# A change to a kernel

A Trainium2 kernel in Tile. Each change is traced through the code before it is run; then its result is given, and at the end why.

## The inputs

From the reference program:

~~~python
D_MODEL = 1024
BATCH = 1
SEQ = 512
DEPTH = 2
CHUNK = 64
N_MIXERS = 2
N_LAYERS_A = (DEPTH + 1) // 2
N_LAYERS_B = DEPTH // 2
A_HEADS = 8
A_HEAD_DIM = 64
A_V_DIM = 2 * A_HEAD_DIM
Q_BLOCK = 128
T5_BUCKETS = 32
T5_MAX_DIST = 1024
B_HEADS = 16
B_HEAD_DIM = D_MODEL // B_HEADS
LEFT_CHUNKS = 8
BAND = (LEFT_CHUNKS + 1) * CHUNK
MAX_REL = 256
N_EXPERTS = 16
N_GROUPS = 4
E_PER_GROUP = N_EXPERTS // N_GROUPS
TOPK_GROUPS = 1
TOP_K = 2
D_FF_EXPERT = 512
NORM_EPS = 1e-6
NEG_INF = -1e30
kernel_name = "hybrid_diffattn_chunkattn_grouped_moe"
_drawn_inputs = setup_inputs
def setup_inputs(seed: int = 0) -> dict:
    key = jax.random.key(seed)
    ks = jax.random.split(key, 24)
    D, F, E = D_MODEL, D_FF_EXPERT, N_EXPERTS
    nrm = lambda k, shape, s: jax.random.normal(k, shape, jnp.float32) * s
    gain = lambda k, shape: 1.0 + 0.02 * jax.random.normal(k, shape, jnp.float32)
    return {
        "x": nrm(ks[0], (BATCH, SEQ, D), 1.0),
        "c": nrm(ks[1], (BATCH, D), 1.0),
        "ada_w": nrm(ks[2], (DEPTH, D, 6 * D), 0.5 * D ** -0.5),
        "ada_b": nrm(ks[3], (DEPTH, 6 * D), 0.01),
        "norm_mix_g": gain(ks[4], (DEPTH, D)),
        "norm_ffn_g": gain(ks[5], (DEPTH, D)),
        "t5_bias": nrm(ks[6], (T5_BUCKETS, A_HEADS), 0.2),
        "a_w_qkv": nrm(ks[7], (N_LAYERS_A, D, 3 * D), D ** -0.5),
        "a_q_gain": gain(ks[8], (N_LAYERS_A, A_HEAD_DIM)),
        "a_k_gain": gain(ks[9], (N_LAYERS_A, A_HEAD_DIM)),
        "a_lambda": nrm(ks[10], (N_LAYERS_A, 4, A_HEAD_DIM), 0.1),
        "a_subln_g": gain(ks[11], (N_LAYERS_A, A_V_DIM)),
        "a_w_o": nrm(ks[12], (N_LAYERS_A, D, D), D ** -0.5),
        "b_w_qkv": nrm(ks[13], (N_LAYERS_B, D, 3 * D), D ** -0.5),
        "b_q_gain": gain(ks[14], (N_LAYERS_B, B_HEAD_DIM)),
        "b_k_gain": gain(ks[15], (N_LAYERS_B, B_HEAD_DIM)),
        "b_rel_bias": nrm(ks[16], (N_LAYERS_B, B_HEADS, 2 * MAX_REL + 1), 0.2),
        "b_w_o": nrm(ks[17], (N_LAYERS_B, D, D), D ** -0.5),
        "router_w": nrm(ks[18], (D, E), D ** -0.5),
        "router_bias": nrm(ks[19], (E,), 0.01),
        "moe_w_gate": nrm(ks[20], (DEPTH, E, D, F), D ** -0.5),
        "moe_w_up": nrm(ks[21], (DEPTH, E, D, F), D ** -0.5),
        "moe_w_down": nrm(ks[22], (DEPTH, E, F, D), F ** -0.5),
    }
def setup_inputs(seed=0):
    import zlib
    import numpy as np
    out = dict(_drawn_inputs(seed))
    spreads = {}
    factors = {'norm_mix_g': 4.612,
     'a_q_gain': 7.605,
     'a_k_gain': 5.93,
     'a_subln_g': 3.519,
     'b_q_gain': 8.0,
     'b_k_gain': 8.0,
     'b_rel_bias': 4.97}
    for name, (base, spread) in spreads.items():
        noise = np.random.default_rng([zlib.crc32(name.encode()), seed]).standard_normal(out[name].shape)
        drawn = base * np.exp(spread * noise) if base else spread * noise
        out[name] = __import__('jax').numpy.asarray(drawn.astype(out[name].dtype))
    for name, factor in factors.items():
        out[name] = (out[name] * factor).astype(out[name].dtype)
    return out
~~~

## The kernel

This version passes the check below. Parts that the changes do not touch are left out, as marked.

~~~python
import math
from contextlib import ExitStack
from itertools import islice
import numpy as np
import concourse.bass as bass
import concourse.tile as tile
from concourse import mybir
from concourse._compat import with_exitstack
F32 = mybir.dt.float32
F32R = mybir.dt.float32r
BF = mybir.dt.bfloat16
F16 = mybir.dt.float16
I32 = mybir.dt.int32
AF = mybir.ActivationFunctionType
OP = mybir.AluOpType
AX = mybir.AxisListType
PSUM = bass.MemoryType.PSUM
DRAM = bass.MemoryType.DRAM
D = 1024
S = 512
NT = S // 128
NE = 16
FF = 512
EPS = 1e-6
# ... lines 25 to 31 stand in the diff
class Ring:
    def __init__(self, nc, pool, tag, bufs):
        self.nc, self.pool, self.tag, self.bufs = nc, pool, tag, bufs
        self.todo, self.ready, self.live = [], [], []
    def add(self, items):
        self.todo.extend(items)
        self.pump()
    def pump(self):
        while len(self.live) < self.bufs and self.todo:
            ap = self.todo[0]
# ... lines 42 to 45 left out
            self.todo.pop(0)
# ... lines 47 to 52 left out
    def take(self):
        return self.ready.pop(0)
    def done(self, t):
        for v in self.live:
            if v[0] is t:
                v[1] = True
        while self.live and self.live[0][1]:
            self.live.pop(0)
        self.pump()
def run_streams(streams):
    live = [[g, float(tot), 0.0] for g, tot in streams]
# ... lines 64 to 78 left out
):
    nc = tc.nc
    V, A, P, G = nc.vector, nc.scalar, nc.tensor, nc.gpsimd
    ctx.enter_context(tc.manual_schedule())
    const = ctx.enter_context(tc.tile_pool(name="const", bufs=1))
    small = ctx.enter_context(tc.tile_pool(name="small", bufs=3))
    dram = ctx.enter_context(tc.tile_pool(name="dram", bufs=1, space=DRAM))
    ringp = ctx.enter_context(tc.tile_pool(name="ring", bufs=1))
    psum = ctx.enter_context(tc.tile_pool(name="psum", bufs=1, space=PSUM))
    def bank(tag, bufs):
        return psum.tile([128, 512], F32, tag=tag, name=tag, bufs=bufs)
    def bc_row(ap, off, n):
        return bass.AP(tensor=ap.tensor, offset=ap.offset + off, ap=[[0, 128], [1, n]])
    def col(ap, off, p, n=1):
        return bass.AP(tensor=ap.tensor, offset=ap.offset + off, ap=[[n, p], [1, n]])
    def flip(b):
        v = b.rearrange("p (t i) -> p t i", i=128)
        return bass.AP(tensor=v.tensor, offset=v.offset + 127, ap=[list(v.ap[0]), list(v.ap[1]), [-1, 128]])
    bg, fin_bg = [], []
    def bg_step(n=1, q=None):
        for _ in range(n):
            v = q if q is not None else fin_bg or bg
            if v:
                v.pop(0)()
    def rsqrt1(s0, s1, out, eng=V):
# ... lines 104 to 121 left out
        G.tensor_scalar(m, src, scale, eps, op0=OP.mult, op1=OP.add)
        G.tensor_scalar(y.bitcast(I32), m.bitcast(I32), -0.5, float(0x5F3759DF), op0=OP.mult, op1=OP.add)
        for _ in range(3):
# ... lines 125 to 129 left out
    def rsqrt(n, src, scale, eps, later=None, out=None):
# ... lines 131 to 148 left out
    xs = const.tile([128, NT, D], F32)
# ... lines 150 to 153 left out
    A.activation(cth, ccol, AF.Exp, scale=-1.0)
    V.tensor_scalar(cth, cth, 1.0, None, op0=OP.add)
    V.reciprocal(cth, cth)
    V.tensor_mul(csil, ccol, cth)
    R_A = 3
    ring = Ring(nc, ringp, "ring", R_A)
    def ada_item(l, g, j):
        return [bass.AP(tensor=ada_w.tensor, offset=ada_w.offset + (l * D + j) * 6 * D + g * 2048,
                        ap=[[8 * 6 * D, 128], [2048, 1], [1, 2048]])]
    def ada_item0(h, i):
        return [bass.AP(tensor=ada_w.tensor, offset=ada_w.offset + j * 6 * D + h * 512,
                        ap=[[8 * 6 * D, 128], [D, 2], [1, 512]]) for j in (2 * i, 2 * i + 1)]
    def qkv_item(w, blk, q):
# ... lines 167 to 174 stand in the diff
    BLOCKS += [("wo", 0, q) for q in range(4)]
    ADA_SEQ = [(0, 1), (0, 2), (1, 0), (1, 1), (1, 2)]
    def w_at(l, n):
        return (1, 0)[l] if 1 <= n <= 11 else 0
    ada_list = [(l, g, j) for l, g in ADA_SEQ for j in range(8)]
    ada_after = ([0, 4, 4, 4, 4, 4, 3, 3, 2, 2, 2, 0, 0, 0, 0, 0], [0, 0, 1, 1, 1, 1, 1, 2, 1, 0, 0, 0, 0, 0, 0, 0])
    ADA_ENG = dict(zip(ADA_SEQ, [(), (0, 1, 3, 4, 6, 7), (0, 2, 4, 6), (0, 3, 6), (0, 1, 3, 4, 6, 7)]))
    def w_item(l, b):
        kind, i, q = b
        if kind == "qkv":
# ... lines 185 to 187 left out
    def mixer_items(l):
        items = []
        for n in range(len(BLOCKS)):
            new = [ada_item(*al.pop(0)) for _ in range(ada_after[l][n])]
# ... lines 192 to 195 left out
    ring.add([ada_item0(0, i) for i in range(4)] + [w_item(0, BLOCKS[0])] + [ada_item0(1, i) for i in range(4)]
             + mixer_items(0))
# ... lines 198 to 204 left out
        for nb in range(2):
            square(t, nb, bank("s", 2))
    jp = const.tile([128, 128], I32)
    G.iota(jp, pattern=[[1, 128]], base=0, channel_multiplier=-1)
    ident = const.tile([128, 128], F32)
    V.tensor_scalar(ident, jp, 0.0, None, op0=OP.is_equal)
    before = const.tile([128, 128], F16)
    V.tensor_scalar(before, jp, 0.0, None, op0=OP.is_gt)
# ... lines 213 to 217 left out
    G.iota(slot1, pattern=[[1, 128]], base=1, channel_multiplier=0,
           allow_small_or_imprecise_dtypes=True)
# ... lines 220 to 229 left out
    G.iota(seq, pattern=[[1, NE]], base=0, channel_multiplier=0, allow_small_or_imprecise_dtypes=True)
# ... lines 231 to 254 left out
    def gains(rws, lamb, lpr):
        V.tensor_copy(rw[:, :, :NE], rws)
        V.scalar_tensor_tensor(gain, qg[:, :, 0:1], 0.125, qg[:, :, 1:2], op0=OP.mult, op1=OP.mult)
        V.tensor_scalar(subg, subg, 1.0 - lambda_init, None, op0=OP.mult)
# ... lines 259 to 261 left out
        A.activation(lam2[:, 2:4], lam2[:, 0:2], AF.Exp)
        V.tensor_sub(nlam, lam2[:, 3:4], lam2[:, 2:3])
        V.tensor_scalar(nlam, nlam, -lambda_init, None, op0=OP.add)
    modd = dram.tile([2, 6 * D], F32, name="modd")
    rowsA = dram.tile([8, RELW], F32, name="rowsA")
    rowsB = dram.tile([16, RELW], F32, name="rowsB")
    wsp = ctx.enter_context(tc.tile_pool(name="wsp", bufs=4))
    def split_half(raw, k, scale=None, eng=V, later=None):
        s = slice(1024 * k, 1024 * k + 1024)
# ... lines 271 to 277 stand in the diff
        else:
            later.append(lambda: eng.tensor_sub(lo, raw[:, s], hi.bitcast(F32)))
        return hi, lo
    mod_ps, adap = {}, []
    mcol = const.tile([128, 2, 4, 8], F32)
    pe_bg = []
    def cols(l, mr, at):
        cb = bank("tr", 2)
        for j in range(4):
            P.transpose(cb[:, 128 * j:128 * j + 128], mr[:, j:512:4], ident)
        for i, h, q in at:
            s = slice(4 * h, 4 * h + 4)
            if i % 2:
                V.scalar_tensor_tensor(mcol[:, l, i, s], cb[:, 32 * q:512:128], 1.0, (gmix if i == 1 else gffn)[:, l, s],
                                       op0=OP.add, op1=OP.mult)
            else:
                V.tensor_copy(mcol[:, l, i, s], cb[:, 32 * q:512:128])
    def ada_start(l, g):
        if 1 not in mod_ps and l:
            b = adap[1].tile([128, NT, 256], F32, tag="g1", name="adab", bufs=1)
            mod_ps[1] = b[:, 0:2, :].rearrange("p a b -> p (a b)")
            G.memset(mod_ps[1], 0.0)
        if 1 not in mod_ps:
            mod_ps[1] = adap[0].tile([128, 512], F32, name="adab")
            mod_ps[2] = adap[0].tile([128, 512], F32, tag="p", name="moda", bufs=4)
            for b in mod_ps.values():
                V.memset(b, 0.0)
# ... lines 305 to 310 stand in the diff
    def ada_first(h, i):
        raw = ring.take()
        t = raw.rearrange("p (j n w) -> p j n w", j=2, n=2)
        if 0 not in mod_ps:
            mod_ps[0] = bank("ada", 1)
        o = [mod_ps[0][64 * h + 32 * n:64 * h + 32 * n + 32, :] for n in range(2)]
        for j in range(2):
            for n in range(2):
                P.matmul(o[n], csil[:, 2 * i + j:2 * i + j + 1].to_broadcast([128, 32]), t[:, j, n, :],
                         start=(i == 0 and j == 0), stop=(i == 3 and j == 1))
            for n in range(2 if i == 3 and j == 0 else 0):
                q = 64 * n + 32 * h
                P.matmul(o[n], ones_f[q:q + 1, :].to_broadcast([1, 32]), mod_ps[1][q:q + 1, :],
                         start=False, stop=False)
        ring.done(raw)
        if i == 3:
            s = slice(64 * h, 64 * h + 64)
# ... lines 328 to 332 left out
    def ada_sum(l, g, v, w, last):
        first = 0 not in mod_ps
        if first:
            mod_ps[0] = bank("ada", 1)
        for n in range(4):
            wn = w[:, 512 * n:512 * n + 512] if v is not ones_f else w[n // 2][:, 512 * (n % 2):512 * (n % 2) + 512]
            P.matmul(mod_ps[0][32 * n:32 * n + 32, :], v.to_broadcast([128, 32]), wn, start=first, stop=last)
        if last:
            ada_end(l, g)
    def ada_next(l, g, j, acc):
        if ada_tot:
            ada_tot.pop()()
        t = ring.take()
        ej = ADA_ENG[l, g]
        if j == 4:
            ada_start(l, g)
        if j not in ej:
            ada_sum(l, g, csil[:, j:j + 1], t, j == 7)
            ring.done(t)
            return
# ... lines 353 to 367 stand in the diff
        ada_tot.append(lambda: ada_sum(l, g, ones_f, acc, j == 7))
    ada_tot = []
    def ada_end(l, g):
# ... lines 371 to 376 stand in the diff
            pe_bg.append(lambda: G.dma_start(
                bass.AP(tensor=modd.tensor, offset=modd.offset + l * 6 * D + g * 2048 + n * 512,
                        ap=[[512, 2], [1, 512]]), mr[32 * n:32 * n + 64:32, :]))
    def keep_busy(n):
        b = bank("s", 2)
        for t in range(n):
            P.matmul(b, ident, xs[:, t % NT, 0:512], start=True, stop=True)
    first_low = []
    def first_parts():
        raw = ring.take()
        parts = [split_half(raw, k, later=first_low) for k in range(2)]
        first_low.append(lambda: ring.done(raw))
        return parts
    def mixer(l, on_half, on_x, before_tail, tail_side, first):
        stk, st = ExitStack(), ExitStack()
        attk = stk.enter_context(tc.tile_pool(name="attk", bufs=1))
        att = st.enter_context(tc.tile_pool(name="att", bufs=1))
# ... lines 394 to 398 left out
        htp = hst.enter_context(tc.tile_pool(name="htp", bufs=1, side="right"))
# ... lines 400 to 410 left out
        while first_low:
            first_low.pop(0)()
        if l == 0:
            v0, v1 = (att.tile([128, NT * 256], F32, tag="v", name="v", bufs=2) for _ in range(2))
            oh, t5s = v0[0:32, 0:RELW], v0[0:32, RELW:RELW + 8]
            ra, rbt = v1[0:8, 0:RELW], v1[32:48, 0:RELW]
            rws = v1[:, RELW:RELW + 8 * NE].rearrange("p (j e) -> p j e", e=NE)
# ... lines 418 to 421 left out
            raw = ring.take()
            first = [split_half(raw, 0, eng=V)]
            cols_first(0)
        state = {}
        def load_split(i):
            raws, parts = [], []
            def piece(k):
# ... lines 429 to 438 stand in the diff
        cur = first
        state["cur"] = load_split(1)
        acc = [bank("mm", 2), bank("mm", 2), bank("s", 2), bank("s", 2)]
        raw0 = att.tile([128, NT, 256], F32, tag="g1", name="raw0", bufs=1)
        def acc_j(j):
            wh, wl = cur[j // 4]
            w = slice(256 * (j % 4), 256 * (j % 4) + 256)
            for t in range(NT):
                for i, (a, b) in enumerate(((hT_hi, wh), (hT_lo, wh), (hT_hi, wl))):
                    P.matmul(acc[t][:, :256], a[:, j, 128 * t:128 * t + 128], b[:, w],
                             start=(j == 0 and i == 0), stop=(j == 7 and i == 2))
        def turn_j(j):
            b = bank("o", 1) if j in (2, 5) else bank("tr", 2)
            for t in range(NT):
                P.transpose(b[:, 128 * t:128 * t + 128], xn[t][:, 512 * (j // 4) + j % 4:512 * (j // 4) + 512:4], ident)
# ... lines 454 to 478 left out
        for v in steps_:
# ... lines 480 to 485 left out
            elif v >= 10:
# ... lines 487 to 489 left out
        for t in range(NT):
            A.activation(raw0[:, t, :], acc[t][:, :256], AF.Copy)
        if l == 0:
            gains(rws, lamb, lpr)
            for o, n in ((0, 512), (512, 128)):
                b = bank("o", 1)
                P.matmul(b[0:8, :n], t5s, oh[:, o:o + n], start=True, stop=True)
                V.tensor_copy(ra[:, o:o + n], b[0:8, :n])
            G.dma_start(rowsA, ra)
            V.tensor_copy(rbt[:, 0:256], rbt[:, 256:257].to_broadcast([16, 256]))
# ... lines 500 to 506 stand in the diff
        def load_T(p):
            if p > 7:
                return
            n = 1 if l == 0 else 2
            rows = rowsA if l == 0 else rowsB
            for i in range(n):
                t = att.tile([128, 512], F32, tag="T", name="T", bufs=2 + 2 * l)
                G.memset(t[64:128, 448:512], NEG)
                o = rows.offset + (n * p + i) * RELW + 1
                G.dma_start(t[0:64, :], bass.AP(tensor=rows.tensor, offset=o, ap=[[1, 64], [1, 512]]))
                G.dma_start(t[64:128, 0:448], bass.AP(tensor=rows.tensor, offset=o + 64, ap=[[1, 64], [1, 448]]))
                Tt[p, i] = t
        def post_qk(i, q, raw):
            sq = htp.tile([128, NT, 256], F32, tag="big", name="big", bufs=4)
            A.activation(sq, raw, AF.Square)
            ss = small.tile([128, 16], F32, tag="ss", name="ss")
            bg.extend([lambda: None] * 9)
            bg.append(lambda: V.tensor_reduce(ss, sq.rearrange("p t (h d) -> p (t h) d", d=64),
                                              axis=AX.X, op=OP.add))
            r = rsqrt(16, ss, 1.0 / 64, EPS, later=bg)
# ... lines 527 to 545 stand in the diff
            def tick():
                nonlocal n_y
                n_y += 1
                bg_step(3)
                if pe_bg and n_y in (3, 6, 9):
                    pe_bg.pop(0)()
                if side and n_y >= slots_[-len(side)] and n_y in slots_:
                    side.pop(0)()
            if kind == "qkv":
                raw = (att if i == 2 else htp).tile([128, NT, 256], F32, tag="v" if i == 2 else "big", name="raw",
                                                    bufs=2 if i == 2 else 4)
            for t in range(NT):
                ts_ = slice(128 * t, 128 * t + 128)
                if kind == "qkv":
                    ps = bank("mm", 2)
                    k = 0
                    for j in range(8):
                        hi, lo = parts[j // 4]
                        w = slice(256 * (j % 4), 256 * (j % 4) + 256)
                        for a, b in ((hT_hi, hi), (hT_lo, hi), (hT_hi, lo)):
                            P.matmul(ps[:, :256], a[:, j, ts_], b[:, w], start=(k == 0), stop=(k == 23))
                            k += 1
                            if k == 24:
                                A.activation(raw[:, t, :], ps[:, :256], AF.Copy)
                            if k % 8 == 0:
                                tick()
                                yield 870.0
                else:
                    ohi, olo = oT[q]
                    for nb in range(2):
# ... lines 576 to 585 stand in the diff
                            on_half(t, nb, ps)
                            bg_step(5)
                        tick()
                        yield 1300.0
                        if q == 3:
                            on_x(t, nb)
            while side:
                side.pop(0)()
            while pe_bg and kind == "wo":
                pe_bg.pop(0)()
            state["cur"] = nxt
            if kind == "wo":
                if q == 3:
                    on_x(NT, 0)
            elif i == 2:
                qkvT[q, 2] = raw
            else:
                post_qk(i, q, raw)
        def flush_post():
# ... lines 605 to 607 left out
            i, q, raw = state.pop("post")
            tiles = []
            for pr in range(2):
                hi, lo = (att.tile([128, S], F32R, tag=f"{'qk'[i]}T{n}", name=f"{'qk'[i]}T{n}", bufs=3 - i)
# ... lines 612 to 630 left out
        def att_stream(q):
            v = qkvT[q, 2]
            ohi, olo = oT[q] = o_tiles(q)
            ob = {}
            def scores(pr, qt):
# ... lines 636 to 646 left out
                for m in range(2):
                    T = Tt[2 * q + pr, 0 if l == 0 else m]
                    p = att.tile([128, 512], F32, tag="p", name="p", bufs=4)
                    V.tensor_tensor_reduce(out=p[:, :nk], in0=pst[m][:, :nk], in1=T[:, 512 - nk:],
                                           scale=-1.0, scalar=3e38, op0=OP.add, op1=OP.min,
# ... lines 652 to 702 left out
            def finish_a(pr):
# ... lines 704 to 706 left out
                on = att.tile([128, 4, 128], F32, tag="on", name="on", bufs=1)
# ... lines 708 to 714 left out
                for t in range(NT):
                    fin_bg.append(lambda t=t: V.scalar_tensor_tensor(
                        on[:, t, :], on[:, t, :], r4[:, t:t + 1], subg, op0=OP.mult, op1=OP.mult))
                return on
            def parts_o(ohi, olo, pr, b):
                oh_ = ohi[:, pr, :].rearrange("p (t i) -> p t i", i=128)
                A.activation(oh_, flip(b), AF.Copy)
                V.tensor_sub(olo[:, pr, :].rearrange("p (t i) -> p t i", i=128), flip(b), oh_.bitcast(F32))
            def finish_b(ohi, olo, pr, on):
                if on is None:
                    return
                bg_step(len(fin_bg), fin_bg)
                b = bank("tr", 2)
                for t in range(NT):
                    P.transpose(b[:, 128 * t:128 * t + 128], on[:, t, :], ident)
                parts_o(ohi, olo, pr, b)
# ... lines 731 to 737 stand in the diff
                    scored[i - 1] = pr, qt, weigh(pr, qt, pl, st_)
                if fin:
                    wait -= 1
                    if wait == 0:
                        finish_b(*fin)
                        fin = None
                if i - 3 in turned_:
                    pr, qt, pT = turned_.pop(i - 3)
                    values(pr, qt, pT)
                    if qt == NT - 1:
                        fin, wait = (ohi, olo, pr, finish_a(pr)), 3
                if i - 2 in scored:
                    pr, qt, pl = scored.pop(i - 2)
# ... lines 751 to 756 left out
                yield 1.0
            state["fin"] = fin
        def att_cost():
            return 11.0
        idx = {b: n for n, b in enumerate(BLOCKS)}
# ... lines 762 to 781 stand in the diff
            run_streams(streams)
            for _ in main:
                pass
            flush_post()
            if n == 4:
# ... lines 787 to 798 stand in the diff
        return 1 if u and u not in TWO else 0
    def weights_items(l, ids, expert):
        def src(w, v):
            return w[l, v:v + 1] if v < NS else w[l, bass.ds(expert(v), 1)]
        def gu(w, v, h):
            return lambda: (v < NS or "t" in ids) and [src(w, v).rearrange("o (h p j) f -> p (o h) j f", p=128, j=4)[:, h]]
        def dn(v, h):
            return lambda: (v < NS or "t" in ids) and [src(moe_w_down, v).rearrange("o (p h d) f -> p (o h) d f", p=128, h=2)[:, h]]
        it = []
        for u in range(NU + 1):
            up, down = [], []
            if u < NU:
                k = "raw" if u in TWO else "gu"
                up = [(k, gu(w, v, h)) for w in (moe_w_gate, moe_w_up) for h in range(2) for v in UNITS[u]]
            if u:
                down = [("gu" if h < n_split(u - 1) else "dn", dn(v, h)) for h in range(2) for v in UNITS[u - 1]]
# ... lines 815 to 818 left out
    first = None
    for l in range(2):
        tp, mst, rst = (ExitStack() for _ in range(3))
        hs = dram.tile([S, D], F32, name=f"hs{l}")
        xb = dram.tile([S, D], F32, name=f"xb{l}")
        srw = small.tile([128, NE], F32, tag="srw", name="srw", bufs=2)
# ... lines 825 to 836 stand in the diff
            if v not in rows_of:
                rows_of[v] = nc.values_load(ids["t"][0:1, v:v + 1], engines=[mybir.EngineType.SP], min_val=0, max_val=NE - 1)
            return rows_of[v]
        items = weights_items(l, ids, expert)
        pieces = list(items)
        def ring_of(w):
            return (ring, T["ring"], T.get("ring2"))[w]
        def pass_on():
            while pieces and pieces[0][0] == "dn":
                r = ring_of(pieces.pop(0)[2])
                down_q.append((r, r.take()))
        def split_next(eng=V, later=None):
            if open_:
                r, raw = open_.pop()
                split_q.append(split_half(raw, 1, eng=eng, later=later))
                if later is None:
                    r.done(raw)
                else:
                    later.append(lambda: r.done(raw))
                return
            pass_on()
            if pieces and pieces[0][0] == "gu":
                r = ring_of(pieces.pop(0)[2])
                raw = r.take()
                split_q.append(split_half(raw, 0, eng=eng, later=later))
                open_.append((r, raw))
        def raw_next():
            pass_on()
            k, _, w = pieces.pop(0)
# ... lines 866 to 868 left out
        def on_start():
            p = T["p"]
            T["rwa"] = p.tile([128, 8, 32], F32, name="rwa")
# ... lines 872 to 876 left out
        def on_half(t, nb, ps):
            A.activation(ps, xs[:, t, 512 * nb:512 * nb + 512], AF.Square, accum_out=T["ss"][:, t, nb:nb + 1])
        def on_cols(t, k):
            if k == 0:
                T["hT"] = T["p"].tile([128, 8, 128], F32, name="hTr", tag="hTr", bufs=1)
# ... lines 882 to 900 left out
        def on_router(t):
# ... lines 902 to 905 left out
            for j in range(8):
                P.matmul(T["lg"][32 * t:32 * t + 32, 0:128], T["rwa"][:, j, :], T["hT"][:, j, :],
                         start=(j == 0), stop=(j == 7))
        def on_x(t, nb):
            if t + nb == 0:
                on_start()
            elif nb:
# ... lines 913 to 915 left out
                T["keep"] = lambda: nc.sync.dma_start(xb[128 * t:128 * t + 128, :], xs[:, t, :])
                if t < NT - 1:
                    T.pop("keep")()
            elif t:
                on_cols(t - 1, 1)
                on_row(t - 1)
            if t == NT:
                on_router(NT - 1)
# ... lines 924 to 930 stand in the diff
        for _ in tail:
            pass
        lgb = bank("tr", 2)
        P.transpose(lgb[:, 0:128], T["lsb"], ident)
        keep_busy(5)
        sc = small.tile([128, NT, NE], F32, tag="sc", name="sc", bufs=1)
        E4 = [128, NT, NE]
        V.tensor_tensor(sc, lgb[:, 0:128].rearrange("p (t e) -> p t e", e=32)[:, :, :NE],
                        rstd[:, :, None].to_broadcast(E4), op=OP.mult)
        V.tensor_tensor(sc, sc, srw[:, None, :].to_broadcast(E4), op=OP.add)
        A.activation(sc, sc, AF.Exp, scale=-1.0)
        bg_step(len(late), late)
        tp.close()
        ast.close()
        rt = mst.enter_context(tc.tile_pool(name="route", bufs=1))
        g2 = rt.tile([128, D], F32, name="g2")
        sst = ExitStack()
        tmp = sst.enter_context(tc.tile_pool(name="tmp", bufs=1))
        V.tensor_scalar(sc, sc, 1.0, None, op0=OP.add)
# ... lines 950 to 982 left out
        V.tensor_scalar(top, rk, 2.0, None, op0=OP.is_lt)
# ... lines 984 to 995 left out
        idx = rt.tile([128, NU], I32, name="idx")
# ... lines 997 to 1019 left out
        def slots(u, i=True, w=True):
# ... lines 1021 to 1051 left out
        def scatter(ix, y, n=128):
            G.indirect_dma_start(out=xb, out_offset=bass.IndirectOffsetOnAxis(ap=ix[0:n], axis=0), in_=y[0:n],
                                 in_offset=None, bounds_check=S - 1, oob_is_err=False, compute_op=OP.add)
        slot_rows(0)
        slots(0, w=False)
        gather(0)
        sst.close()
        mp = mst.enter_context(tc.tile_pool(name="moe", bufs=1))
        b2 = bank("tr", 2)
        for t in range(NT):
            P.matmul(b2[:, 0:NE], ones_b, Mb[:, t, :], start=(t == 0), stop=(t == NT - 1))
        cnt = rt.tile([128, NE], F32, name="cnt")
        key = rt.tile([128, NE], F32, name="key")
        perm = rt.tile([128, NR, NR], F32, name="perm")
        place = rt.tile([128, NR], F32, name="place")
        less = rt.tile([128, NE], F32, name="less")
        flag = rt.tile([1, 1], I32, name="flag")
# ... lines 1069 to 1075 stand in the diff
        def places():
            V.tensor_copy(cnt, b2[:, 0:NE])
            V.scalar_tensor_tensor(key, cnt, -float(NE), seq, op0=OP.mult, op1=OP.add)
            sh = [128, NR, NR]
            k = key[:, NS:]
            V.tensor_tensor(perm, k[:, None, :].to_broadcast(sh), k[:, :, None].to_broadcast(sh), op=OP.is_lt)
            V.tensor_reduce(place, perm, axis=AX.X, op=OP.add)
            V.memset(less[:, 0:NS], 0.0)
            V.tensor_scalar(less[:, NS:], place, NL - 0.5, 64.0, op0=OP.is_gt, op1=OP.mult)
# ... lines 1085 to 1087 left out
        def order_experts():
            sh = [128, NR, NR]
            V.tensor_tensor(perm, seq[:, 0:NR, None].to_broadcast(sh), place[:, None, :].to_broadcast(sh), op=OP.is_equal)
# ... lines 1091 to 1119 left out
        def t_row(b, i, f):
            A.activation(f, b[:, 128 * (i % 4):128 * (i % 4) + 128], AF.Identity,
                         scale=mcol[:, l, 3, i:i + 1], bias=mcol[:, l, 2, i:i + 1])
        def t_parts(src, step=4):
            hi = mp.tile([128, 8, 128], F32R, tag="hgTh", name="hgTh")
            lo = mp.tile([128, 8, 128], F32R, tag="hgTl", name="hgTl")
# ... lines 1126 to 1182 left out
        def act2(t, u, pool):
            V.scalar_tensor_tensor(t, t, 0.5, u, op0=OP.mult, op1=OP.mult)
            return t
        def evac_y(w, banks, y):
            for nb in range(2):
                s = slice(512 * nb, 512 * nb + 512)
                V.scalar_tensor_tensor(y[:, s], banks[nb], w, g2[:, s], op0=OP.mult, op1=OP.mult)
            return y
        def overflow():
            cv = nc.values_load(flag[0:1, 0:1], min_val=-128, max_val=S)
            with tc.If(cv > 0):
                with tc.tile_pool(name="ovf", bufs=1) as op_:
                    gate_weights()
                    pe4 = op_.tile([128, NT], F32, name="pe4")
                    rm = op_.tile([128, 1], F32, name="rm")
                    ax4 = op_.tile([128, NT, 5], BF, name="ax4")
# ... lines 1199 to 1205 stand in the diff
                    G.memset(hgo, 0.0)
                    with tc.For_i(0, NE, 1) as ev:
                        V.tensor_copy(pe4, posm[:, :, bass.ds(ev, 1)])
                        V.tensor_scalar(rm, less[:, bass.ds(ev, 1)], -128.0, None, op0=OP.add)
                        V.tensor_scalar(pe4, pe4, rm, None, op0=OP.add)
                        V.tensor_copy(ax4, aux[:, :, bass.ds(ev, 1), :])
                        wsrc = [w[l, bass.ds(ev, 1)].rearrange("o (h p j) f -> p (o h) j f", p=128, j=4)
                                for w in (moe_w_gate, moe_w_up, moe_w_down)]
                        def piece(i, j, nb):
                            w = wbuf[(j + nb) % 2]
                            nc.sync.dma_start(w, wsrc[i][:, j // 4, j % 4, 512 * nb:512 * nb + 512])
                            return w
                        with tc.For_i(0, NT, 1):
# ... lines 1219 to 1228 left out
                            gb, ub = bank("mm", 2), bank("s", 2)
                            for i, bb in enumerate((gb, ub)):
                                for j in range(8):
                                    P.matmul(bb, hTo[:, j, :], piece(i, j, 0), start=(j == 0), stop=(j == 7))
                            heo = act2(act1(gb, mp, "hgTf", 1), ub, mp)
                            heTo = t_mid(heo, mp)
                            ob = [bank("o", 1), bank("ada", 1)]
                            for j in range(4):
                                for nb in range(2):
                                    P.matmul(ob[nb], heTo[:, j, :], piece(2, j, nb), start=(j == 0), stop=(j == 3))
                            scatter(ixo, evac_y(wso, ob, yo))
                            V.tensor_scalar(pe4, pe4, -128.0, None, op0=OP.add)
        def load_rows():
            for t in range(NT):
                nc.sync.dma_start(xs[:, t, :], xb[128 * t:128 * t + 128, :])
# ... lines 1244 to 1250 stand in the diff
                s = slice(512 * nb, 512 * nb + 512)
                V.scalar_tensor_tensor(y[:, s], banks[nb], wsl[:, e:e + 1], g2[:, s], op0=OP.mult, op1=OP.mult)
                A.activation(hi[:, s], y[:, s], AF.Copy)
                V.tensor_sub(lo[:, s], y[:, s], hi[:, s].bitcast(F32))
            ysplit[e] = (hi, lo)
        def combine(e, tiles):
            for c in tiles:
                t, nb = c
                if e == PAIR[0]:
                    n = TILES.index(c) // 2
                    cb[c] = bank(("mm", "s", "tr", "o" if c == TILES[6] else "ada")[n], 2 if n < 3 else 1)
                for k in range(2):
                    P.matmul(cb[c], spread[e][:, t, :], ysplit[e][k][:, 512 * nb:512 * nb + 512],
# ... lines 1264 to 1278 left out
        split_next(later=low)
        split_next(later=low)
# ... lines 1281 to 1283 left out
        slots(1, w=False)
# ... lines 1285 to 1290 left out
        for e in range(NU + 1):
# ... lines 1292 to 1305 left out
            if e:
                f = t_mid(he.pop(e - 1), mp)
                heT[e - 1] = [f]
                if n_split(e - 1):
                    hi, lo = (mp.tile([128, 2, 128], F32R, tag=f"heT{n}", name=f"heT{n}") for n in "hl")
# ... lines 1311 to 1329 left out
            parts = [split_q.pop(0) for _ in range(2 * n_split(e - 1))]
            yb2 = []
            for nb in range(2):
                b = bank("o" if nb == 0 else "ada", 1)
                w = slice(512 * nb, 512 * nb + 512)
                for j, (wh, wl) in enumerate(parts):
                    three(b, hT_[1][:, j, :], hT_[2][:, j, :], wh[:, w], wl[:, w], j == 0, False)
                for j in range(len(parts), 4):
                    c = slice(D * (j % 2) + 512 * nb, D * (j % 2) + 512 * nb + 512)
                    if two:
                        pair(b, hT_[0][:, j, :], [v[:, c] for _, v in raws[2 * (j // 2):2 * (j // 2) + 2]], j == 0, j == 3)
                    else:
                        P.matmul(b, hT_[0][:, j, :], raws[j // 2 - len(raws)][1][:, c], start=(j == 0), stop=(j == 3))
                yb2.append(b)
            for r, wd in raws:
                r.done(wd)
            while len(split_q) < 4 and (open_ or pieces and pieces[0][0] != "raw"):
                split_next()
            next_slots(e)
# ... lines 1349 to 1355 stand in the diff
                    scatter(idx2[:, TWO.index(e - 1):TWO.index(e - 1) + 1], y)
                else:
                    scatter(idx[:, e - 1:e], y)
            if e == NU - 2:
                load_rows()
        combine(PAIR[0], TILES[6:])
        for c in TILES:
            combine(PAIR[1], [c])
            t, nb = c
            s = slice(512 * nb, 512 * nb + 512)
            V.tensor_add(xs[:, t, s], xs[:, t, s], cb.pop(c))
            if l == 0:
                square(t, nb, mp.tile([128, 512], F32, tag="th", name="sq", bufs=2))
            else:
                nc.sync.dma_start(out.rearrange("b (t p) d -> p (b t) d", p=128)[:, t, s], xs[:, t, s])
        first = first_parts() if l == 0 else None
        rst.close()
        mst.close()
def _t5_onehot():
    rel = np.arange(RELW) - S
    nb, mx = 16, 8
# ... lines 1377 to 1386 left out
def kernel(**inputs):
# ... lines 1388 to 1394 left out
    for name in _INS + ["t5_onehot"]:
        a = np.ascontiguousarray(ins[name])
        arrays[f"in_{name}_dram"] = a
        args.append(nc.dram_tensor(f"in_{name}_dram", a.shape, mybir.dt.from_np(a.dtype),
                                   kind="ExternalInput").ap())
    for i, (shape, dtype) in enumerate(_OUTS):
        args.append(nc.dram_tensor(f"out_{i}_dram", shape, mybir.dt.from_np(np.dtype(dtype)),
                                   kind="ExternalOutput").ap())
# ... lines 1403 to 1406 left out
~~~

## The check

Each version is built for the chip and then run in the instruction-level simulator with its race detector on. The run must end, and the outputs must be finite and agree with the reference within bounds. A version can fail by a data race, a semaphore race, a deadlock, NaN or inf, wrong values, a read of memory that it has not written, or a refusal by the build. The simulator fills memory that was never written with NaN and refuses most reads of bytes that still belong to an earlier tile. Tile gives a tile its slot at its first write; tiles of one tag take their slots in the order in which the code first writes them, while other ready work may be reordered; a deadlock over slots is found when the kernel is built.

## Change 1, to the kernel above

~~~diff
--- before.py
+++ after.py
@@ -25,7 +25,7 @@
 NEG = -1e30
 RELW = 640
 NS = 2
-NP = 3
+NP = 4
 NL = NE - NS - 2 * NP
 NR = NE - NS
 OOB = 1024.0
@@ -167,8 +167,8 @@
         return [bass.AP(tensor=w.tensor, offset=w.offset + 512 * h * 3 * D + blk * D + q * 256,
                         ap=[[4 * 3 * D, 128], [3 * D, 4], [1, 256]]) for h in range(2)]
     def wo_item(w, q):
-        return [bass.AP(tensor=w.tensor, offset=w.offset + q * 256 * D,
-                        ap=[[D, 128], [128 * D, 2], [1, D]])]
+        return [bass.AP(tensor=w.tensor, offset=w.offset + q * 256 * D + 512 * nb,
+                        ap=[[D, 128], [128 * D, 2], [1, 512]]) for nb in range(2)]
     BLOCKS = []
     for q in range(4):
         BLOCKS += [("qkv", 0, q), ("qkv", 1, q), ("qkv", 2, q)]
@@ -271,7 +271,8 @@
         hi = wsp.tile([128, 1024], F32R, tag="whi", name="whi")
         lo = wsp.tile([128, 1024], F32R, tag="wlo", name="wlo")
         if scale is not None:
-            G.tensor_mul(raw[:, s], raw[:, s], scale)
+            r3 = raw[:, s].rearrange("p (j f) -> p j f", j=2)
+            V.tensor_mul(r3, r3, scale[:, None, 512 * k:512 * k + 512].to_broadcast([128, 2, 512]))
         A.activation(hi, raw[:, s], AF.Copy)
         if later is None:
             eng.tensor_sub(lo, raw[:, s], hi.bitcast(F32))
@@ -305,6 +306,7 @@
             nc.sync.dma_start(mod_ps[1][0:128:32, :],
                               bass.AP(tensor=ada_b.tensor, offset=ada_b.offset, ap=[[512, 4], [1, 512]]))
             return
+        assert not pe_bg
         G.dma_start(mod_ps[1][0:128:32, :],
                     bass.AP(tensor=ada_b.tensor, offset=ada_b.offset + l * 6 * D + g * 2048,
                             ap=[[512, 4], [1, 512]]))
@@ -353,15 +355,12 @@
         cj = csil[:, j:j + 1]
         for k in range(2):
             w = t[:, 1024 * k:1024 * k + 1024]
-            if k == 0:
-                if j == ej[0]:
-                    V.tensor_scalar(acc[k], w, cj, None, op0=OP.mult)
-                else:
-                    V.scalar_tensor_tensor(acc[k], w, cj, acc[k], op0=OP.mult, op1=OP.add)
+            if j != ej[0]:
+                V.scalar_tensor_tensor(acc[k], w, cj, acc[k], op0=OP.mult, op1=OP.add)
+            elif k:
+                A.activation(acc[k], w, AF.Copy, scale=cj)
             else:
-                A.activation(acc[k] if j == ej[0] else w, w, AF.Copy, scale=cj)
-                if j != ej[0]:
-                    G.tensor_add(acc[k], acc[k], w)
+                V.tensor_scalar(acc[k], w, cj, None, op0=OP.mult)
         ring.done(t)
         if j < ej[-1]:
             return
@@ -371,6 +370,7 @@
         mr = mod_ps[1]
         V.tensor_add(mr, mod_ps.pop(0), mr)
         at = (((1, 2), (0, 0)), ((2, 2),), ((3, 0),))[g]
+        pe_bg.append(lambda: None)
         pe_bg.append(lambda: cols(l, mr, [(i, h, q + h) for i, q in at for h in range(2)]))
         if g:
             n = 2 * g - 2
@@ -429,10 +429,7 @@
                 if k == 0:
                     raws.append(ring.take())
                 raw = raws[0]
-                if BLOCKS[i][0] == "wo":
-                    parts.append(split_half(raw, k, state["g1"], eng=(G if k else V)))
-                else:
-                    parts.append(split_half(raw, k, eng=(V if k else G)))
+                parts.append(split_half(raw, k, state["g1"] if BLOCKS[i][0] == "wo" else None))
                 if k == 1:
                     ring.done(raw)
             return parts, piece
@@ -500,7 +497,9 @@
             G.dma_start(rowsB, rbt)
         qkvT = {}
         def o_tiles(q, dt=F32R):
-            return [attk.tile([128, 2, S], dt, tag=f"o{h}{q % 3}", name=f"o{h}{q % 3}") for h in range(2)]
+            if q == 3:
+                return [state["o"].tile([128, 2, S], dt, tag="y", name="o3", bufs=2) for h in range(2)]
+            return [attk.tile([128, 2, S], dt, tag=f"o{h}{q}", name=f"o{h}{q}") for h in range(2)]
         ada_acc = [t.rearrange("p a b -> p (a b)") for t in o_tiles(2, F32)]
         Tt = {}
         oT = {}
@@ -527,19 +526,64 @@
             v3 = raw.rearrange("p t (h d) -> p (t h) d", d=64)
             bg.append(lambda: V.tensor_mul(v3, v3, r[:, :, None].to_broadcast([128, 16, 64])))
             state["post"] = (i, q, raw)
+        wo_raw, wo_parts = {}, {}
+        def wo_split(q, nb):
+            if nb == 0:
+                wo_raw[q] = ring.take()
+            wo_parts[q, nb] = split_half(wo_raw[q], nb)
+            if nb == 1:
+                ring.done(wo_raw.pop(q))
+        def wo_block():
+            wo_split(2, 0)
+            todo = {3: (0, 1), 8: (1, 1), 10: (2, 1)}
+            nxt = load_split(15)
+            n_y = 0
+            for nb in range(2):
+                ns = slice(512 * nb, 512 * nb + 512)
+                for t2 in range(0, NT, 2):
+                    banks = [bank("mm", 2) for _ in range(2)]
+                    for q in range(3):
+                        hi, lo = wo_parts[q, nb]
+                        ohi, olo = oT[q]
+                        for t, ps in zip((t2, t2 + 1), banks):
+                            ts_ = slice(128 * t, 128 * t + 128)
+                            k = 0
+                            for j in range(2):
+                                w = slice(512 * j, 512 * j + 512)
+                                for a, b in ((ohi, hi), (olo, hi), (ohi, lo)):
+                                    P.matmul(ps, a[:, j, ts_], b[:, w], start=(q == 0 and k == 0), stop=(q == 2 and k == 5))
+                                    k += 1
+                            if q == 2:
+                                V.tensor_mul(ps, ps, state["g1"][:, ns])
+                                V.tensor_add(xs[:, t, ns], xs[:, t, ns], ps)
+                            n_y += 1
+                            bg_step(3)
+                            if pe_bg and n_y % 3 == 0:
+                                pe_bg.pop(0)()
+                            if n_y in todo:
+                                wo_split(*todo[n_y])
+                            if n_y in (14, 22):
+                                nxt[1](n_y // 22)
+                            yield 1300.0
+            state["cur"] = nxt
         def main_block(n):
             kind, i, q = BLOCKS[n]
+            if kind == "wo" and q < 3:
+                yield from wo_block()
+                return
             parts, _ = state["cur"]
-            nxt = load_split(n + 1) if n + 1 < len(BLOCKS) else None
+            nxt = load_split(n + 1) if n + 1 < 12 else None
             adas = [ada_list.pop(0) for _ in range(ada_after[l][n])]
             w_side = [lambda k=k: nxt[1](k) for k in range(2)] if nxt else []
+            if n == 11:
+                w_side = [lambda k=k: wo_split(k, 0) for k in range(2)]
             side = []
             side += [lambda a=a: ada_next(*a, ada_acc) for a in adas]
             o = w_at(l, n)
             side[o:o] = w_side
-            if not nxt:
+            if kind == "wo":
                 side = list(tail_side)
-            slots_ = [1, 3, 5, 7, 9, 11] if kind == "qkv" else [1, 3, 4, 5, 6] if nxt else [1, 3]
+            slots_ = [1, 3, 5, 7, 9, 11] if kind == "qkv" else [1, 3]
             if len(side) > len(slots_):
                 slots_ = [1, 3, 4, 5, 7, 8, 9, 11]
             n_y = 0
@@ -576,10 +620,11 @@
                         ps = bank("mm", 2)
                         k = 0
                         ns = slice(512 * nb, 512 * nb + 512)
+                        hi, lo = parts[nb]
                         for j in range(2):
-                            hi, lo = parts[j]
+                            w = slice(512 * j, 512 * j + 512)
                             for a, b in ((ohi, hi), (olo, hi), (ohi, lo)):
-                                P.matmul(ps, a[:, j, ts_], b[:, ns], start=(k == 0), stop=(k == 5))
+                                P.matmul(ps, a[:, j, ts_], b[:, w], start=(k == 0), stop=(k == 5))
                                 k += 1
                         V.tensor_add(xs[:, t, ns], xs[:, t, ns], ps)
                         if q == 3:
@@ -731,7 +776,7 @@
             state["finish_b"] = finish_b
             steps = [(pr, qt) for pr in range(2) for qt in range(NT)]
             scored, turned_, fin = {}, {}, state.pop("fin", None)
-            wait = 3
+            wait = 3 if q < 3 else 2
             for i in range(len(steps) + 3):
                 if i - 1 in scored:
                     pr, qt, pl, st_ = scored[i - 1]
@@ -762,20 +807,20 @@
         groups = []
         for q in range(4):
             groups.append([idx["qkv", i, q] for i in range(3)])
-        groups.append([idx["wo", 0, q] for q in range(3)])
+        groups.append([idx["wo", 0, 0]])
         load_T(0)
         groups[0] = groups[0][1:]
         post_qk(0, 0, raw0)
         for n, ns in enumerate(groups):
             main = main_stream(ns)
-            held = 3 if l == 0 and n == 4 else 0
-            streams = [(islice(main, 24 - held) if held else main, 4 * 2600.0 * len(ns) * ((1.15 if l else 0.95) if n == 4 else 1.0))]
+            held = 7 if l == 0 and n == 4 else 0
+            streams = [(islice(main, 24 - held) if held else main, 4 * 2600.0 * (3 * (1.15 if l else 0.95) if n == 4 else len(ns)))]
             if 1 <= n <= 4:
                 streams.append((att_stream(n - 1), att_cost()))
             if n == 3:
                 while ada_tot:
                     ada_tot.pop()()
-                while pe_bg:
+                while l and pe_bg:
                     pe_bg.pop(0)()
                 state["g1"] = att.tile([128, D], F32, tag="g1", name="g1", bufs=1)
                 G.dma_start(state["g1"], bc_row(modd, l * 6 * D + 2 * D, D))
@@ -787,12 +832,12 @@
                 state["finish_b"](*state.pop("fin"))
             if n == 3:
                 hst.close()
-                before_tail()
+                state["o"] = before_tail()
         st.close()
         return stk, main_stream([idx["wo", 0, 3]])
     UNITS = [(v,) for v in range(NS + NL)]
     for i in range(NP):
-        UNITS.insert(NS + 3 * i, (NS + NL + i, NE - 1 - i))
+        UNITS.insert(NS + 2 * i, (NS + NL + i, NE - 1 - i))
     NU = len(UNITS)
     TWO = [u for u in range(NU) if len(UNITS[u]) == 2]
     def n_split(u):
@@ -825,12 +870,14 @@
         rstd = small.tile([128, NT], F32, tag="rstd", name="rstd", bufs=2)
         T = {}
         def before_tail():
+            T["y"] = mst.enter_context(tc.tile_pool(name="yrows", bufs=1, side="right"))
             T["ring"] = Ring(nc, mst.enter_context(tc.tile_pool(name="mring", bufs=1, side="right")), "mring", R_M)
             T["ss"] = small.tile([128, NT, 2], F32, tag="ssx", name="ssx")
             ring.add([a for _, a, w in items if w == 0])
             T["ring"].add([a for _, a, w in items if w == 1])
             if l == 0:
                 ring.add([w_item(1, BLOCKS[0])] + mixer_items(1))
+            return T["y"]
         split_q, down_q, open_ = [], [], []
         ids, rows_of = {}, {}
         def expert(v):
@@ -924,7 +971,7 @@
                 T["lsb"] = T["p"].tile([128, 128], F32, name="lsb")
                 A.activation(T["lsb"], T["lg"][:, 0:128], AF.Copy)
                 late.pop(0)()
-        ast, tail = mixer(l, on_half, on_x, before_tail, 2 * [split_next], first)
+        ast, tail = mixer(l, on_half, on_x, before_tail, 2 * [lambda: split_next(G)], first)
         T["ring2"] = Ring(nc, rst.enter_context(tc.tile_pool(name="mring2", bufs=1, side="right")), "mring2", R_N)
         T["ring2"].add([a for _, a, w in items if w == 2])
         T["p"] = tp.enter_context(tc.tile_pool(name="trans", bufs=1, side="right"))
@@ -1069,7 +1116,7 @@
         gw = rt.tile(E4, F32, name="gw")
         gsum = rt.tile([128, NT], F32, name="gsum")
         def moved(src, n):
-            s = mp.tile([128, n, NR, NR], F32, tag="y", name="moved", bufs=2)
+            s = T["y"].tile([128, n, NR, NR], F32, tag="y", name="moved", bufs=2)
             sh = [128, n, NR, NR]
             V.tensor_tensor(s, src[:, :, None, :].to_broadcast(sh), perm[:, None, :, :].to_broadcast(sh), op=OP.mult)
             V.tensor_reduce(src, s, axis=AX.X, op=OP.add)
@@ -1199,7 +1246,7 @@
                     ixo = op_.tile([128, 1], I32, name="ixo")
                     wso = op_.tile([128, 1], F32, name="wso")
                     oho = mp.tile([128, NT, 128], BF, tag="heTh", name="oho")
-                    hgo = mp.tile([128, D], F32, tag="y", name="hgo", bufs=2)
+                    hgo = T["y"].tile([128, D], F32, tag="y", name="hgo", bufs=2)
                     yo = mp.tile([128, D], F32, tag="hgTl", name="yo")
                     hTo = yo.rearrange("p (j i) -> p j i", i=128)
                     wbuf = [mp.tile([128, 512], F32, tag=f"spread{i}", name="wbuf") for i in range(2)]
@@ -1244,7 +1291,7 @@
         TILES = [(t, nb) for nb in range(2) for t in range(NT)]
         ysplit, cb = {}, {}
         def split_y(e, banks):
-            y = mp.tile([128, D], F32, tag="y", name="y", bufs=2)
+            y = T["y"].tile([128, D], F32, tag="y", name="y", bufs=2)
             hi = wsp.tile([128, D], F32R, tag="whi", name="whi")
             lo = wsp.tile([128, D], F32R, tag="wlo", name="wlo")
             for nb in range(2):
@@ -1349,7 +1396,7 @@
             if e - 1 in PAIR:
                 split_y(e - 1, yb2)
             else:
-                y = mp.tile([128, D], F32, tag="y", name="y", bufs=2)
+                y = T["y"].tile([128, D], F32, tag="y", name="y", bufs=2)
                 evac_y(wsl[:, e - 1:e], yb2, y)
                 if two:
                     scatter(idx[:, e - 1:e], y, 64)
~~~

### Trace

1. The diff, hunk by hunk.
- `NP` 3→4: `NL`, `UNITS`, `NU`, `TWO`.
- `wo_item`: two APs of 2×512, split by output half `nb`.
- `split_half` scale: VectorE, broadcast over j.
- `ada_start`: `assert not pe_bg`.
- `ada_next`: first `acc[1]` on ScalarE, later adds on VectorE.
- `ada_end`: an empty `pe_bg` entry first.
- `load_split`: both subtractions on VectorE.
- `o_tiles(3)`: pool `yrows`, tag "y".
- `wo_block`: wo 0..2 accumulate in "mm" banks; `load_split(15)`; block 11 runs `wo_split`; `parts[nb]` in block 15.
- `wait` is 2 for q=3.
- Group 4 is one block, `held` 7; `pe_bg` flush only for l=1.
- `before_tail` opens `yrows`; pair insertion spacing 2; tail splits on G; "y" tiles move from `mp`.

2. Layout of `wo_item`. Each AP carries 128 partitions × 2×512 = 1024 elements, so raw columns 0..1023 are output half 0, with j at 512·j. `split_half(raw, k, ...)` therefore yields half k. Block 15 uses `hi, lo = parts[nb]` and `w = slice(512 * j, ...)`; `wo_block` does likewise. The scale `scale[:, None, 512 * k:512 * k + 512]` matches half k on both j. Layout and gate agree.

3. VectorE takes PSUM in `V.tensor_mul(ps, ps, state["g1"][:, ns])`: one PSUM input, one SBUF input, fp32 output. The Trainium skill's PSUM page allows one PSUM tensor input and 4-byte writes. `q == 2` comes after the `stop`, so the whole sum over q is scaled once. Block 15 is scaled in its weights instead and gets no second multiplication.

4. Count of `n_y` in `wo_block`: nb 2 × t2 2 × q 3 × t 2 = 24 yields. For nb=0: q0 at 1,2; q1 at 3,4; q2 at 5,6; then 7,8; 9,10; 11,12. For nb=1, add 12. Group 4's `24 - held` = 17 still leaves 7 for `for _ in main`, before `st.close()`, so `g1` is alive at 22.

5. Can `wsp` (4 slots) deadlock? Block 11 holds two splits; `wo_split(0,0)` and `(1,0)` come at ticks 9 and 11 (`slots_[-2:]`) and take block 10's slots. `(2,0)` takes block 11's first, after its matmuls. At 3, `(0,1)` takes block 11's second. At 8, `(1,1)` takes `(0,0)`'s slot, last read at 8. At 10, `(2,1)` takes `(1,0)`'s, last read at 10. At 14, `nxt[1](0)` takes `(2,0)`'s, last read at 12. At 22, `22//22` = 1 takes `(0,1)`'s, last read at 20. Each former reader precedes its reuse, and each first use follows its split: (0,1) is read at 13, (1,1) at 15, (2,1) at 17. No cycle.

6. Ring with `R_A = 3`: wo0, wo1, wo2 are all held when `(2,0)` is called. Block 11's raw was marked done in block 10, so three slots suffice. `(0,1)` marks wo0 done at 3, the pump can start wo3, and 14 takes it. `ada_after` is 0 from block 11, so no ada item lies between them. The order matches.

7. Is `oT[2]` written before `wo_block` reads it? In layer 0 its pr=1 half comes from the carried `fin`, at `finish_b`. With `wait` 2 that is att call 2 (i=1). First q=2 matmul: main call 5. The body of `run_streams` is left out; its arguments imply progress in proportion to the totals. l=0: a main step is 1300/29640 = 0.0439, an att step 0.0909. Under least-progress choice: main 1, att 1, main 2, main 3 (0.1316), att 2. l=1: 1300/35880 = 0.0362; main 3 reaches 0.1087, then att 2. Both put `finish_b` before call 5. At `wait` 3, att 3 would wait until main passed 0.1818, which is after call 5 for l=0; the new value closes this.

8. Does `assert not pe_bg` fire? Each qkv block pops at 3, 6, 9. (0,1) ends in block 2 at 11 with three entries; block 3 drains them, and j=4 of (0,2) is in block 4. (0,2) has 7 in `ej`, so its sum runs at block 5's first `ada_next`; pops at 3, 6, 9 drain it; j=4 of (1,0) is in block 6. (1,0) ends in block 7 at 3, two entries, drained at 6 and 9; j=4 of (1,1) is in block 9. (1,1) ends in block 10 at 11 and drains in block 11, in time for (1,2) in layer 1. It stays silent.

9. `while l and pe_bg`: at n=3 in layer 0, blocks up to 8 are done and (1,1) has reached j=3, so nothing is pending. The `g1` row it then reads, `modd[0, 2D:3D]`, was stored by (0,1) in block 3. In layer 1, (1,2)'s last sum is flushed there, and its `pe_bg` too, before tag "g1" is reused.

10. `ada_acc` shares tags o02/o12 with `o_tiles(2)`. The last add of (1,1), j=6, is in block 10; its sum pops at j=7, tick 11. In layer 0 `oT[2]` is first written at i=9 of att_stream(2), about 9/11 of group 3, in block 11. `A.activation(acc[k], w, AF.Copy, scale=cj)` has a legal [128,1] scale and writes the whole `acc[1]` before any add.

11. `yrows`: `state["o"] = before_tail()` at the end of n=3 precedes att_stream(3). Two 4 KiB tiles fill the two slots; their last readers are block 15's matmuls, before `moved`. `moved` needs 784·n bytes, within 4 KiB up to n=5. The pool opens below `mring` on the right after `hst.close()` and closes in `mst.close()` after the upper pools. It adds 8 KiB during group 4, while `mp` later loses 8 KiB; `R_M` is left out, so no total can be formed.

12. Two live "mm" banks across yields: does the att stream want "mm"? The printed banks are "tr" in `finish_b`; scores and values are left out. Nothing printed in `att_stream` takes "mm".

13. `NP` 4: NL 6, NR 14. Inserts at 2, 4, 6, 8 give 0,1,(8,15),2,(9,14),3,(10,13),4,(11,12),5,6,7; NU = 12. Ranks 6..13 are paired, matching `NL - 0.5`; excess rows go to `overflow`. `load_rows` at e=10 follows the scatter of unit 9, leaving 10 and 11, which are not pairs. Neighbour patterns (pair after split, split after pair) occur with spacing 3 as well. Ring assignment and slot code are left out.

14. `split_next(G)`: the subtraction is SBUF to SBUF, legal on GpSimd.

15. The riskiest access is `wo_block`'s read of `oT[2]` at n_y=5, closed by `wait = 3 if q < 3 else 2`. Remaining doubt lies in unprinted SBUF sizes and ring code. The forecast is that the version passes.

Verdict before the run: it passes the check (chance of passing: 80 in 100).

### Result

The version passed the check. It also gave the right result on a Trainium2 chip.

## Why change 1 passed

A near version deadlocked:

~~~text
DeadlockException: Deadlock detected!
Tile ring_3707 (needed by I-3708, InstDMACopy from kernel.py::50) is waiting for a slot of tag 'ring' (without tag= or offset=, a tile's tag is its name) of pool 'ring' (bufs=3); all of that tag's slots are held by ring_3281, ring_3399, ring_3444.
Tile o00_3237 (needed by I-3628, InstActivation from kernel.py::764) is waiting for a slot of tag 'o00' (without tag= or offset=, a tile's tag is its name) of pool 'attk' (bufs=1); all of that tag's slots are held by o00_893.
If the tiles on a line above must be live at the same time, raise bufs= for their tag or give some of them another tag.
  line 1446, in kernel: with _tile.TileContext(nc) as tc:
~~~

From that version to this one (the hunks that bear on the fault; 4 others are left out):

~~~diff
--- before.py
+++ after.py
@@ -498,5 +498,7 @@
         qkvT = {}
         def o_tiles(q, dt=F32R):
-            return [attk.tile([128, 2, S], dt, tag=f"o{h}{q % 3}", name=f"o{h}{q % 3}") for h in range(2)]
+            if q == 3:
+                return [state["o"].tile([128, 2, S], dt, tag="y", name="o3", bufs=2) for h in range(2)]
+            return [attk.tile([128, 2, S], dt, tag=f"o{h}{q}", name=f"o{h}{q}") for h in range(2)]
         ada_acc = [t.rearrange("p a b -> p (a b)") for t in o_tiles(2, F32)]
         Tt = {}
@@ -831,5 +833,5 @@
             if n == 3:
                 hst.close()
-                before_tail()
+                state["o"] = before_tail()
         st.close()
         return stk, main_stream([idx["wo", 0, 3]])
@@ -869,4 +871,5 @@
         T = {}
         def before_tail():
+            T["y"] = mst.enter_context(tc.tile_pool(name="yrows", bufs=1, side="right"))
             T["ring"] = Ring(nc, mst.enter_context(tc.tile_pool(name="mring", bufs=1, side="right")), "mring", R_M)
             T["ss"] = small.tile([128, NT, 2], F32, tag="ssx", name="ssx")
@@ -875,4 +878,5 @@
             if l == 0:
                 ring.add([w_item(1, BLOCKS[0])] + mixer_items(1))
+            return T["y"]
         split_q, down_q, open_ = [], [], []
         ids, rows_of = {}, {}
~~~

The place most easily broken is the home of `oT[3]`. `wo_block` reads `oT[q]` for q = 0, 1, 2 in every output half, so `oT[0]` keeps its last reader until its nb=1, t2=2 pass, near the end of group 4. `att_stream(3)` runs beside it in the same group and calls `o_tiles(3)`.

The near version tagged by `q % 3`, so `o_tiles(3)` asked for tags o00 and o10, one slot each. Its message shows this: "Tile o00_3237 ... is waiting for a slot of tag 'o00'", held by `o00_893`. The write of `oT[3]` had to wait for `wo_block`'s last reads of `oT[0]`, at `n_y` 19 and 20 of 24, while those reads likely wait in turn on work queued behind that write. The other line is a ring tile waiting with all three ring slots held. Its load, I-3708, is numbered after I-3628, so it may be part of the cycle or only a consequence of it; the message does not say which.

Here `if q == 3:` takes the two tiles from `state["o"]`, tag "y", `bufs=2`. `state["o"] = before_tail()` runs at the end of n == 3, before `att_stream(3)`, and the pool stays open in `mst` past block 15. The later "y" users follow block 15's matmuls in the code. That Tile finds the cycle at build is shown; its exact engine chain is not printed.

The trace in hindsight. Step 11 covers the deciding place: both "y" slots and their order are right, but it does not say that `oT[0]` now lives through `wo_block`, so that the old `q % 3` tag would collide. Steps 5 and 6 test slots for `wsp` and the ring only.

Step 8's count holds: for (0,1), g=1 gives the empty entry, `cols` and one store of two rows, which is three, and block 3 pops them at 3, 6 and 9.

Step 7 guessed at the left-out body of `run_streams`, step 12 at the left-out scores and values, step 11 at space. The pass settles the assert, space and build-time slot doubts.

To carry over. When a change makes one block read several earlier tiles to its end, check each tile whose tag is reused by a stream running beside that block, and that its new slot is free without waiting for the block.
